# A change to a kernel

A Trainium2 kernel in Tile. Each change is traced through the code before it is run; then its result is given, and at the end why.

## The inputs

From the reference program:

~~~python
D_MODEL = 1024
BATCH = 1
SEQ = 512
DEPTH = 1
CHUNK = 64
N_MEM = 256
EPS = 1e-6
NEG_INF = -1e30
N_NORMS = 6
BRANCH_DIM = D_MODEL // 2
N_BRANCH = 3
HEAD_DIM = 64
A_Q_HEADS = BRANCH_DIM // HEAD_DIM
A_KV_HEADS = 2
A_GROUP = A_Q_HEADS // A_KV_HEADS
A_Q_DIM = A_Q_HEADS * HEAD_DIM
A_KV_DIM = A_KV_HEADS * HEAD_DIM
WINDOW = 128
WINDOW_CHUNKS = WINDOW // CHUNK
ATT_BLOCK = 128
SGU_CHUNK = 128
SGU_GROUPS = 4
SGU_DIM = BRANCH_DIM
SGU_GROUP_DIM = SGU_DIM // SGU_GROUPS
POOL_WINDOWS = (2, 4, 8, 16)
POOL_GROUPS = 4
POOL_DIM = BRANCH_DIM
POOL_GROUP_DIM = POOL_DIM // POOL_GROUPS
IN_SIZES = (A_Q_DIM, A_KV_DIM, A_KV_DIM, SGU_DIM, SGU_DIM, POOL_DIM, N_BRANCH * D_MODEL)
IN_DIM = A_Q_DIM + 2 * A_KV_DIM + 2 * SGU_DIM + POOL_DIM + N_BRANCH * D_MODEL
MEM_HEADS = 4
MEM_HEAD_DIM = 128
MEM_DIM = MEM_HEADS * MEM_HEAD_DIM
D_FF = 4 * D_MODEL
kernel_name = "hybrid_gated_parallel_streaming_trunk"
_drawn_inputs = setup_inputs
def setup_inputs(seed: int = 0) -> dict:
    key = jax.random.key(seed)
    ks = jax.random.split(key, 20)
    f32 = jnp.float32
    def dense(k, shape, fan_in):
        return jax.random.normal(k, shape, f32) * (fan_in ** -0.5)
    return {
        "x": jax.random.normal(ks[0], (BATCH, SEQ, D_MODEL), f32),
        "mem": jax.random.normal(ks[1], (BATCH, N_MEM, D_MODEL), f32),
        "g_norm": 1.0 + 0.1 * jax.random.normal(ks[2], (DEPTH, N_NORMS, D_MODEL), f32),
        "g_mem": 1.0 + 0.1 * jax.random.normal(ks[3], (DEPTH, D_MODEL), f32),
        "w_in": dense(ks[4], (DEPTH, D_MODEL, IN_DIM), D_MODEL),
        "attn_sinks": 0.5 * jax.random.normal(ks[5], (DEPTH, A_Q_HEADS), f32),
        "w_spatial": dense(ks[6], (DEPTH, SGU_GROUPS, SGU_CHUNK, SGU_CHUNK), SGU_CHUNK),
        "b_spatial": 1.0 + 0.1 * jax.random.normal(ks[7], (DEPTH, SGU_GROUPS, SGU_CHUNK), f32),
        "g_sgu": 1.0 + 0.1 * jax.random.normal(ks[8], (DEPTH, SGU_DIM), f32),
        "w_pool": dense(ks[9], (DEPTH, POOL_GROUPS, POOL_GROUP_DIM, POOL_GROUP_DIM), POOL_GROUP_DIM),
        "pool_scale": 1.0 + 0.1 * jax.random.normal(ks[10], (DEPTH, POOL_DIM), f32),
        "w_branch": dense(ks[11], (DEPTH, N_BRANCH, BRANCH_DIM, D_MODEL), BRANCH_DIM),
        "w_out": dense(ks[12], (DEPTH, D_MODEL, D_MODEL), D_MODEL),
        "w_q_mem": dense(ks[13], (DEPTH, D_MODEL, MEM_DIM), D_MODEL),
        "w_kv_mem": dense(ks[14], (DEPTH, D_MODEL, 2 * MEM_DIM), D_MODEL),
        "w_o_mem": dense(ks[15], (DEPTH, MEM_DIM, D_MODEL), MEM_DIM),
        "w_up": dense(ks[16], (DEPTH, D_MODEL, D_FF), D_MODEL),
        "w_down": dense(ks[17], (DEPTH, D_FF, D_MODEL), D_FF),
    }
def setup_inputs(seed=0):
    import zlib
    import numpy as np
    out = dict(_drawn_inputs(seed))
    spreads = {}
    factors = {'attn_sinks': 23.983}
    for name, (base, spread) in spreads.items():
        noise = np.random.default_rng([zlib.crc32(name.encode()), seed]).standard_normal(out[name].shape)
        drawn = base * np.exp(spread * noise) if base else spread * noise
        out[name] = __import__('jax').numpy.asarray(drawn.astype(out[name].dtype))
    for name, factor in factors.items():
        out[name] = (out[name] * factor).astype(out[name].dtype)
    return out
~~~

## The kernel

This version passes the check below. Parts that the changes do not touch are left out, as marked.

~~~python
import math
from contextlib import ExitStack
import numpy as np
import concourse.bass as bass
import concourse.tile as tile
from concourse import mybir
from concourse._compat import with_exitstack
F32 = mybir.dt.float32
F32R = mybir.dt.float32r
AF = mybir.ActivationFunctionType
ALU = mybir.AluOpType
AX = mybir.AxisListType
P = 128
D = 1024
S = 512
NT = S // P
KD = D // P
HALF = 256
M = 256
EPS = 1e-6
NEG = -8e30
NSLOT, NHALF, NBIG = 29, 9, 8
NRING = 6
WARM = 10
LAG = 2
FILL0 = 2
AHEAD = 4
UPK, UP0 = 4, 5
NPAIR = (2, 4, 4, 4)
FIRST = (0, 4, 12, 20, 28)
T_Q = 0
T_K = T_Q + 4
T_V = T_K + 1
T_SV = T_V + 1
T_SU = T_SV + 4
T_PC = T_SU + 4
T_GATE = T_PC + 4
T_BR = T_GATE + 24
T_OUT = T_BR + 12
T_QM = T_OUT + 8
T_KM = T_QM + 4
T_VM = T_KM + 4
T_OM = T_VM + 4
T_UP = T_OM + 4
T_DN = T_UP + 32
START = (T_K, T_V, T_Q)
N_W = T_DN + 32
C_ID, C_MA, C_M0, C_RC = 0, 128, 384, 640
C_N = 672
V_G, V_GM, V_PS = 0, 48, 56
V_N = 60
@with_exitstack
def trunk(ctx: ExitStack, tc: tile.TileContext, xT, xt0, memT, wst, cst, vec, rows, wsp, wpl, out):
    nc = tc.nc
    tn = ctx.enter_context(tc.tile_pool(name="tn", bufs=1))
    per = ctx.enter_context(tc.tile_pool(name="per", bufs=1))
    wp = ctx.enter_context(tc.tile_pool(name="wp", bufs=1))
    sl = ctx.enter_context(tc.tile_pool(name="sl", bufs=1))
    cp = ctx.enter_context(ExitStack())
    pp = cp.enter_context(tc.tile_pool(name="pp", bufs=8, space=bass.MemoryType.PSUM))
    cs = per.tile([P, C_N], F32, name="cs")
    vc = per.tile([P, 64], F32, name="vc")[:, :V_N]
    ident = cs[:, C_ID:C_ID + P]
    ones = tn.tile([P, 1], F32, name="ones")
    mhalf = tn.tile([P, 4], F32, name="mhalf")
    def slot(name, dt=F32, shape=None):
        return sl.tile(shape or [P, S], dt, name=name, tag="slot", bufs=NSLOT)
    late, extra = [], []
    def half(name):
        return late[1].tile([P, HALF], F32, name=name, tag="half", bufs=NHALF)
    def tiny(name, bufs=3):
        return tn.tile([P, 4], F32, name=name, tag=name, bufs=bufs)
    def pair(name, shape=None):
        return slot(name + "h", F32R, shape), slot(name + "l", F32R, shape)
    def pair_of(pool, name):
        return tuple(pool.tile([P, S], F32R, name=name + z, tag="act", bufs=2 * KD) for z in "hl")
    def bank(name="ps"):
        return pp.tile([P, 512], F32, name=name, tag="ps")
    keep = tc.keep_in_program_order
    def mm(*args, **kw):
        keep(nc.tensor.matmul(*args, **kw))
    def turn(o, i):
        keep(nc.tensor.transpose(o, i, ident))
    wdma = {}
    nparts = [0]
    def parts_of(name, shape=None):
        nparts[0] += 1
        more = nparts[0] % (NRING + len(extra))
        pool, n = (extra[more], 1) if more < len(extra) else (wp, NRING)
        return tuple(pool.tile(shape or [P, 1024], F32R, name=f"w{c}{name}", tag=f"w{c}", bufs=n) for c in ("hi", "lo"))
    nraw = [0]
    def wraw(i):
        nraw[0] += 1
        pool = late[0] if len(extra) > 1 and nraw[0] % 2 else wp
        return pool.tile([P, 1024], F32, name=f"wraw{i}", tag="wraw", bufs=2)
    def wtiles(i):
        return wraw(i), *parts_of(i)
    def wtile(i, fence=()):
        raw, hi, lo = wtiles(i)
        wdma[i] = nc.sync.dma_start(raw, wst[i]).ins
        with ExitStack() as c:
            for ins in fence:
                c.enter_context(tc.issue_after(ins))
            split(hi, lo, raw)
        return hi, lo
    def after(i, dst, src):
        with tc.issue_after(wdma[i]):
            nc.sync.dma_start(dst, src)
    def free(ins):
        return ins
    def split(hi, lo, src, order=free):
        return (order(nc.scalar.copy(hi, src)).ins,
                order(nc.vector.tensor_tensor(lo, src, hi.bitcast(F32), op=ALU.subtract)).ins)
    def split_scaled(hi, lo, src, g, order=free):
        order(nc.scalar.activation(hi, src, AF.Identity, scale=g))
        order(nc.vector.scalar_tensor_tensor(lo, src, g, hi.bitcast(F32), op0=ALU.mult, op1=ALU.subtract))
    def mm3(o, a, b, first, last):
        mm(o, lhsT=a[0], rhs=b[0], start=first, stop=False)
        mm(o, lhsT=a[0], rhs=b[1], start=False, stop=False)
        mm(o, lhsT=a[1], rhs=b[0], start=False, stop=last)
    def blk(w, j, n=P):
        return tuple(z[:, j * n:(j + 1) * n] for z in w)
    def cut(act, lo, hi):
        return tuple(z[:, lo:hi] for z in act)
    def halfcut(hf):
        return hf * HALF, (hf + 1) * HALF
    def gemm(w, act, j0, nk, ps, lo=0, hi=S):
        for k in range(nk):
            mm3(ps, blk(w, j0 + k), cut(act[k], lo, hi), k == 0, k == nk - 1)
    def sqacc(sacc, src, first, n, eng=None, order=free):
        if first:
            order(nc.scalar.activation(sacc, src, AF.Square))
        else:
            sq = half("sq") if n == HALF else slot("sq")
            order(nc.scalar.activation(sq, src, AF.Square))
            order((eng or nc.vector).tensor_tensor(sacc, sacc, sq, op=ALU.add))
    class Rstd:
        def __init__(self, sacc, n, dim=D):
            self.t = n // P
            ps = bank()
            for i in range(self.t):
                mm(ps[:, i:i + 1], lhsT=sacc[:, i * P:(i + 1) * P], rhs=ones, start=True, stop=True)
            ms, self.rs = tiny("ms"), tiny("rs", 4)
            nc.vector.tensor_scalar(ms[:, :self.t], ps[:, :self.t], 1.0 / dim, EPS, op0=ALU.mult, op1=ALU.add)
            nc.gpsimd.tensor_tensor(self.rs[:, :self.t], ms[:, :self.t], mhalf[:, :self.t], op=ALU.pow)
        def spread(self):
            ps = bank()
            for i in range(self.t):
                mm(ps[:, i * P:(i + 1) * P], lhsT=self.rs[:, i:i + 1].broadcast_to([P, P]), rhs=ident,
                   start=True, stop=True)
            return ps[:, :self.t * P]
        def copied(self):
            n = self.t * P
            t = half("rb") if n == HALF else slot("rb")
            self.end = nc.vector.tensor_copy(t, self.spread()).ins
            return t
    with ExitStack() as c1:
        a = c1.enter_context(tc.tile_pool(name="a", bufs=1))
        def whole(name, dt=F32, shape=None):
            return a.tile(shape or [P, 4, HALF], dt, name=name, tag="s", bufs=8)
        rows2 = [a.tile([P, 2, S], F32, name=f"xr{i}", tag="wq", bufs=4) for i in range(4)]
# ... lines 162 to 170 left out
        sink = tn.tile([P, 8], F32, name="sink")
# ... lines 172 to 196 left out
        def block(i, w=None, fence=()):
            ps = bank()
            gemm(w or wtile(i, fence), xg, 0, KD, ps)
            return ps
        def scaled(ps, name):
            t = slot(name)
            nc.vector.tensor_tensor(t, ps, rb0, op=ALU.mult)
            return t
# ... lines 205 to 213 left out
        def slot1(name, dt=F32, shape=None):
            return a.tile(shape or [P, S], dt, name=name, tag="slot1", bufs=4)
# ... lines 216 to 224 left out
        def quad(name, dt=F32R):
            return a.tile([P, 4, S], dt, name=name, tag="y", bufs=4)
        yah, yal = quad("yah"), quad("yal")
        nsink = tn.tile([P, 8], F32, name="nsink")
# ... lines 229 to 233 left out
        def products(n):
            ks = max(n - 1, 0) * P
            ps = {(h, bp): bank() for bp in range(2) for h in range(2)}
            for b in range(4):
                for x, y, z in ((0, 0, 0), (0, 1, 1), (1, 0, 2)):
                    for h in range(2):
                        r = slice(h * 64, (h + 1) * 64)
                        mm(ps[h, b // 2][:, b % 2 * 256:(b % 2 + 1) * 256], lhsT=q[b][x][r, n * P:(n + 1) * P],
                           rhs=kk[y][r, ks:ks + 256], start=z == 0, stop=z == 2)
            for h in range(2):
                raws[2 * n + h] = [ps[h, bp] for bp in range(2)]
        def scores(i):
# ... lines 246 to 255 left out
            sk = sink[:, 4 * h:4 * h + 4]
            nc.vector.scalar_tensor_tensor(ng, mx, -0.125, nsink[:, 4 * h:4 * h + 4], op0=ALU.mult, op1=ALU.min)
            maxed[i] = nc.vector.tensor_tensor(es, sk, ng, op=ALU.add).ins
            for b in range(4):
                z = prob[i][:, b, :]
                nc.scalar.activation(z, z, AF.Exp, bias=ng[:, b:b + 1], scale=0.125, accum_out=den[:, b:b + 1])
            exps.append(nc.scalar.activation(es, es, AF.Exp).ins)
            stats[i] = es, den, rd
        def normalised(i):
            es, den, rd = stats[i]
            nc.vector.tensor_tensor(den, den, es, op=ALU.add)
            nc.vector.reciprocal(rd, den)
            for b in range(4):
                z = prob[i][:, b, :]
                nc.scalar.activation(z, z, AF.Identity, scale=rd[:, b:b + 1])
        def turned(i):
            n, h = units[i]
            ptr[i] = tuple(whole(f"t{i}{z}", F32R, [P, 2, S]) for z in "hl")
            for kb in range(2 if n else 1):
                pt = bank()
                for b in range(4):
                    turn(pt[:, b * P:(b + 1) * P], prob[i][:, b, kb * P:(kb + 1) * P])
                ends[i] = split(*(z[:, kb, :] for z in ptr[i]), pt)
        def mixed(i):
            n, h = units[i]
            r = slice(h * 64, (h + 1) * 64)
            ks = max(n - 1, 0)
            po = bank()
            nb = 2 if n else 1
            for kb in range(nb):
                mm3(po, (vh[:, ks + kb, :], vl[:, ks + kb, :]), tuple(z[:, kb, :] for z in ptr[i]), kb == 0, kb == nb - 1)
            po4 = po[r].rearrange("p (b i) -> p b i", b=4)
            split(yah[r, :, n * P:(n + 1) * P], yal[r, :, n * P:(n + 1) * P], po4)
        def fence(j):
            i = j - FILL0 - AHEAD
            if i >= 0:
                return exps[min(i, len(exps) - 1)], maxed[min(i, len(exps) - 1)]
            return qend if j > 1 else (r0.end,)
        ssv = tn.tile([P, NT], F32, name="ssv")
        vn, wsv = [], []
        def vgate(t):
            if not wsv:
                wsv.extend(wtile(T_SV + i, fence(8 + i)) for i in range(4))
            ps = bank()
            for k in range(KD):
                mm3(ps, cut(xg[k], t * P, (t + 1) * P), blk(wsv[k // 2], k % 2, 512), k == 0, k == KD - 1)
            vn.append(ps)
        def vgelu(t):
            gv = slot1(f"gv{t}")
            nc.scalar.activation(gv, vn[t], AF.Gelu_apprx_tanh, scale=r0.rs[:, t:t + 1])
            nc.scalar.activation(slot("sq"), gv, AF.Square, accum_out=ssv[:, t:t + 1])
            vn[t] = gv
        c, u = quad("c", F32), quad("u", F32)
        def into(z, g, i, j):
            nc.vector.tensor_tensor(z[:, g, :], block(i, None, fence(j)), rb0, op=ALU.mult)
# ... lines 311 to 323 left out
        fill = [lambda g=g: into(c, g, T_PC + g, g) for g in range(4)] + [
            lambda g=g: into(u, g, T_SU + g, 4 + g) for g in range(4)] + [lambda t=t: vgate(t) for t in range(NT)]
        for i in range(len(units) + LAG):
            if i == 0:
                for _ in range(FILL0):
                    fill.pop(0)()
            if i < len(units):
                if i % 2 == 0:
                    products(i // 2)
                scores(i)
            if 1 <= i <= len(units):
                normalised(i - 1)
            if i >= LAG:
# ... lines 337 to 365 left out
        def sub(o, p, q):
            nc.vector.tensor_tensor(o, p, q, op=ALU.subtract)
        def add(o, p, q):
            nc.vector.tensor_tensor(o, p, q, op=ALU.add)
        def mul(o, p, q):
            nc.vector.tensor_tensor(o, p, q, op=ALU.mult)
        def each(y):
            return [tuple(z[:, b, :] for z in y) for b in range(4)]
        ys = {0: each((yah, yal))}
        ncr = tn.tile([P, NT], F32, name="nrs")
        nc.vector.tensor_scalar_mul(ncr, r0.rs, -1.0)
        xs = {i: tuple(whole(f"x{i}{z}", F32R) for z in "hl") for i in (5, 7, 6, 3)}
        def quarters(j):
            lo, hi = rows2[j], rows2[2 + j]
            with tc.issue_after(exps[-1]):
                for i in range(2):
                    for r, k in ((lo, 2 * j + i), (hi, 4 + 2 * j + i)):
                        nc.scalar.activation(r[:, i, :], r[:, i, :], AF.Identity, scale=vc[:, V_G + k:V_G + k + 1])
            a0, a1, b0, b1 = lo[:, :, :HALF], lo[:, :, HALF:], hi[:, :, :HALF], hi[:, :, HALF:]
            def cast(i, src, sign=None):
                h, l = (z[:, 2 * j:2 * j + 2, :] for z in xs[i])
                if sign:
                    split_scaled(h, l, src, sign)
                else:
                    split(h, l, src)
# ... lines 391 to 397 left out
            cast(3, b0)
        def block_of(i, j, tb):
            t = slice(tb * P, (tb + 1) * P)
            if i in xs:
                return tuple(z[:, j, t] for z in xs[i])
            hf, k = {1: (0, j), 2: (0, 4 + j), 4: (1, 4 + j)}[i]
            return tuple(z[:, hf * HALF + tb * P:hf * HALF + (tb + 1) * P] for z in xg[k])
        wq, sg, acc, pss = {}, {}, {}, {}
        def quarter(n, ab, of="wq"):
            got = []
            for pp in range(2):
                t = (a.tile([P, 1024], F32, name=f"wq{ab}", tag="wq", bufs=4) if of == "wq" else wraw(f"q{ab}"))
                nc.sync.dma_start(t, wst[T_GATE + 8 * n + 2 * ab + pp])
                got.append(t)
            return got
        def gathered(n):
            wq[0], wq[1] = quarter(n, 0), quarter(n, 1)
        def plus(q, n, ab):
            for pp in range(2):
                nc.gpsimd.dma_start(q[pp], wst[T_GATE + 8 * n + 2 * ab + pp], accum_op=ALU.add)
        def gready(n, i):
# ... lines 419 to 441 left out
            if i == 5:
                plus(wq[0], n, 3)
                plus(wq[1], n, 3)
            if i == 4 and n < 2:
                gathered(n + 1)
            return ws
        GROUP = {1: "y", 6: "y", 7: "y", 4: "y", 5: "z", 3: "z", 2: "x"}
        AT = {1: (0, 0), 2: (0, 0), 6: (0, 1), 3: (0, 1), 7: (1, 1), 4: (1, 0)}
        def gproduct(n, i, ws):
            for tb in range(2):
                g = GROUP[i]
                if i in (1, 5, 2):
                    pss[g, tb] = bank()
                ps = pss[g, tb]
                for j in range(4):
                    x1, w1 = block_of(i, j, tb), cut(ws[j // 2], j % 2 * 512, j % 2 * 512 + 512)
                    for z, (p1, q1) in enumerate(((0, 0), (0, 1), (1, 0))):
                        mm(ps, lhsT=x1[p1], rhs=w1[q1], start=i in (1, 5, 2) and j == 0 and z == 0,
                           stop=j == 3 and z == 2, skip_group_check=i not in (1, 5, 2))
                if i == 5:
                    continue
                hf, cc = AT[i]
                t = 2 * hf + tb
                if i in (1, 6, 7, 4):
                    sg[t, cc] = (slot1 if cc == hf else slot)(f"g{t}{cc}")
# ... lines 467 to 471 left out
                if i == 7:
                    add(z, z, pss["z", tb])
                if i == 3:
                    add(z, z, ps)
                if i in (2, 3, 4, 7):
                    nc.scalar.activation(z, ps if i == 4 else z, AF.Sigmoid, scale=(ncr if cc else r0.rs)[:, t:t + 1])
                    if n == 0:
                        mul(acc[t, cc], acc[t, cc], z)
        def bunit(n, cc, t, ws):
            ps = bank()
            for b in range(4):
                mm3(ps, cut(ys[n][b], t * P, (t + 1) * P), cut(ws[b // 2], b % 2 * 512, b % 2 * 512 + 512), b == 0, b == 3)
            if n == 0:
                acc[t, cc] = slot(f"acc{t}{cc}")
                nc.scalar.copy(acc[t, cc], ps)
            else:
                z = sg[t, cc]
                mul(z, z, ps)
                add(acc[t, cc], acc[t, cc], z)
        def bready(n, cc):
            return [wtile(T_BR + 4 * n + 2 * cc + p) for p in range(2)]
        def spatial():
            yb = quad("ybh"), quad("ybl")
            ys[1] = each(yb)
            for g in range(4):
                ps = bank()
                for n in range(NT):
                    mm(ps[:, n * P:(n + 1) * P], lhsT=vn[n][:, g * P:(g + 1) * P], rhs=wsT[:, g, :], start=True, stop=True)
                t = slot(f"sp{g}")
                nc.vector.tensor_tensor(t.rearrange("p (n i) -> p n i", n=NT), ps.rearrange("p (n i) -> p n i", n=NT),
                                        bsp[:, g:g + 1, :].broadcast_to([P, NT, P]), op=ALU.add)
                mul(t, t, u[:, g, :])
                split(*ys[1][g], t)
        def pooled():
            ps = [bank() for _ in range(4)]
            for g in range(4):
                mm(ps[g], lhsT=wpool[:, g, :], rhs=c[:, g, :], start=True, stop=True)
            yc = quad("ych"), quad("ycl")
            ys[2] = each(yc)
            for g in range(4):
                split_scaled(*ys[2][g], ps[g], vc[:, V_PS + g:V_PS + g + 1])
        mg = []
        def merged(hf):
            if not mg:
                mg.extend(pair(f"mg{k}") for k in range(KD))
            for k in range(0, KD, 2):
                pt = bank()
                for kk2 in range(2):
                    for tb in range(2):
                        turn(pt[:, kk2 * HALF + tb * P:kk2 * HALF + (tb + 1) * P],
                             acc[2 * hf + tb, k // 4][:, (k % 4 + kk2) * P:(k % 4 + kk2 + 1) * P])
                for kk2 in range(2):
                    nc.scalar.copy(cut(mg[k + kk2], *halfcut(hf))[0], pt[:, kk2 * HALF:(kk2 + 1) * HALF])
# ... lines 525 to 529 left out
        G = [1, 5, 2, 6, 7, 4, 3]
        steps = [("B", 0, 0), ("B", 0, 1), ("S",), ("P",)] + [("G", 0, i) for i in G] + [("G", 1, i) for i in G] + [
            ("B", 1, 0), ("B", 1, 1)] + [("G", 2, i) for i in G] + [("E", 0), ("E", 1)]
        got = {}
        def prepare(st):
            if st == ("B", 0, 1):
                quarters(0)
                for t in range(NT):
                    nc.vector.scalar_tensor_tensor(vn[t], vn[t], rsv[:, t:t + 1], gsg, op0=ALU.mult, op1=ALU.mult)
            if st == ("S",):
                quarters(1)
                gathered(0)
            if st[0] == "B":
                return bready(*st[1:])
            if st[0] == "G":
                return gready(*st[1:])
            if st[0] == "E":
                return bready(2, st[1])
        for n in range(-2, len(steps)):
            if n + 2 < len(steps):
                got[n + 2] = prepare(steps[n + 2])
            if n < 0:
                continue
            st = steps[n]
            if st[0] == "B":
                for t in range(NT):
# ... lines 556 to 560 left out
            if st[0] == "G":
                gproduct(*st[1:], got[n])
        e = got[len(steps) - 2], got[len(steps) - 1]
        for t in range(NT):
            for cc in range(2):
# ... lines 566 to 568 left out
    late.append(ctx.enter_context(tc.tile_pool(name="late", bufs=1)))
    extra.append(late[0])
    x, xend = {}, {}
    def gvec(i, k):
        return vc[:, V_G + i * KD + k:V_G + i * KD + k + 1]
    def rstd(ss, name):
        ms, rs = tiny("ms")[:, 0:1], tiny(name, NT)[:, 0:1]
        nc.vector.scalar_tensor_tensor(ms, ss[:, 0:1], EPS, ss[:, 1:2], op0=ALU.add, op1=ALU.add)
        nc.gpsimd.tensor_tensor(rs, ms, mhalf[:, 0:1], op=ALU.pow)
        return rs
    def squares(ss, c, src):
        nc.scalar.activation(slot("sq"), src, AF.Square, scale=1.0 / 32, accum_out=ss[:, c:c + 1])
    def residual(t, ss, yg):
        rs = rstd(ss, "ry")
        for c in range(2):
            xend[t] = nc.vector.scalar_tensor_tensor(x[t][c], yg[c], rs, x[t][c], op0=ALU.mult, op1=ALU.add).ins
    def factor(t):
        ss = tiny("sx")
        for c in range(2):
            squares(ss, c, x[t][c])
        return rstd(ss, "rx")
    def by_channel(hf, dst, gi):
        for k in range(0, KD, 2):
            pt = bank()
            for j in range(2):
                for tb in range(2):
                    turn(pt[:, j * HALF + tb * P:j * HALF + (tb + 1) * P],
                         x[2 * hf + tb][k // 4][:, (k % 4 + j) * P:(k % 4 + j + 1) * P])
            for j in range(2):
                nc.scalar.activation(cut(dst[k + j], *halfcut(hf))[0], pt[:, j * HALF:(j + 1) * HALF], AF.Identity,
                                     scale=gvec(gi, k + j))
            for j in range(2):
                hi, lo = cut(dst[k + j], *halfcut(hf))
                nc.vector.scalar_tensor_tensor(lo, pt[:, j * HALF:(j + 1) * HALF], gvec(gi, k + j), hi.bitcast(F32),
                                               op0=ALU.mult, op1=ALU.subtract)
    with ExitStack() as c2:
        m = c2.enter_context(tc.tile_pool(name="m", bufs=1))
        late.append(m)
        def big(name, dt=F32, shape=None):
            return m.tile(shape or [P, 4, HALF], dt, name=name, tag="big", bufs=NBIG)
# ... lines 609 to 612 left out
        def fetched(k):
            mt[k] = half(f"mt{k}")
            nc.gpsimd.dma_start(mt[k], memT[k * P:(k + 1) * P, :])
        def memory(k):
            if k + 4 < KD:
                fetched(k + 4)
            split_scaled(*mx[k], mt[k], vc[:, V_GM + k:V_GM + k + 1])
            sqacc(ssm, mt[k], k == 0, M, nc.gpsimd)
        for k in range(4):
            fetched(k)
        def grow(name, at):
            g = big(name, F32, [P, 1024])
            nc.gpsimd.dma_start(g, rows[0:1, at:at + 1024].broadcast_to([P, 1024]))
            return g
# ... lines 627 to 629 left out
        def projected(c, t):
            ps = bank()
            for k in range(KD):
                mm3(ps, cut(mg[k], t * P, (t + 1) * P), blk(wout[c, k // 2], k % 2, 512), k == 0, k == KD - 1)
            if c == 0:
                sss[t] = tiny("sy", NT)
            squares(sss[t], c, ps)
            ygs[t, c] = slot("yg") if c else yg0[t // 2][:, t % 2, :]
            mul(ygs[t, c], ps, g1[:, c * 512:(c + 1) * 512])
            if c:
                residual(t, sss[t], (ygs[t, 0], ygs[t, 1]))
# ... lines 641 to 664 left out
        def keys(h):
            ps = bank()
            gemm(wtile(T_KM + h), mx, 0, KD, ps[:, :M], 0, M)
            t = half("kt")
            nc.vector.tensor_tensor(t, ps[:, :M], rbm, op=ALU.mult)
            kend.append(split(*(z[:, h % 2, :] for z in km[h // 2]), t))
# ... lines 671 to 677 left out
        rsc = [tn.tile([P, NT], F32, name=f"rsc{i}") for i in range(2)]
# ... lines 679 to 682 left out
        def act(name, shape=None, dt=F32R):
            return m.tile(shape or [P, S], dt, name=name, tag="act", bufs=2 * KD)
        def queries(*hs):
            w, ps = [wtile(T_QM + h) for h in hs], [bank() for h in hs]
            for k in range(KD):
                for z, p in zip(w, ps):
                    mm3(p, blk(z, k), xm[k], k == 0, k == KD - 1)
            for h, p in zip(hs, ps):
                qm[h] = pair(f"qm{h}")
                qend[h] = split(*qm[h], p)
        def mscores(h):
# ... lines 694 to 697 left out
            for i in range(2):
# ... lines 699 to 703 left out
                for j in range(2):
                    nc.scalar.activation(s[:, j, :], ps[:, j, :], AF.Exp, bias=ng[:, j:j + 1],
                                         scale=rsc[0][:, 2 * i + j:2 * i + j + 1], accum_out=den[:, j:j + 1])
                nc.vector.reciprocal(rd, den)
                mul(s, s, rd.unsqueeze(2).broadcast_to([P, 2, M]))
        def values(t):
            if not wvm:
                wvm.extend(wtile(T_VM + i, ()) for i in range(4))
            ps = bank()
            for k in range(KD):
                mm3(ps, cut(mx[k], t * P, (t + 1) * P), blk(wvm[k // 2], k % 2, 512), k == 0, k == KD - 1)
            vm[t] = pair(f"vm{t}")
            split_scaled(*vm[t], ps, rm.rs[:, t:t + 1])
        def mturned(h):
            for kb in range(2):
                pt = bank()
                for t in range(NT):
                    turn(pt[:, t * P:(t + 1) * P], sx[h][t // 2][:, t % 2, kb * P:(kb + 1) * P])
                ptm[h, kb] = (act(f"p{h}{kb}h"), act(f"p{h}{kb}l")) if h < 2 else pair(f"p{h}{kb}")
                split(*ptm[h, kb], pt)
        def mmixed(h):
            po = bank()
            for kb in range(2):
                mm3(po, cut(vm[kb], h * P, (h + 1) * P), ptm[h, kb], kb == 0, kb == 1)
            om[h] = act(f"om{h}h"), act(f"om{h}l")
            oend[h] = split(*om[h], po)
        values(0)
        for h in range(3):
            queries(h)
        mscores(0)
        mscores(1)
        queries(3)
        wom = {i: wtile(T_OM + i, qend[1 + i // 2]) for i in (0, 2)}
        mscores(2)
        mturned(0)
        mscores(3)
        values(1)
        mturned(1)
        mmixed(0)
        mmixed(1)
        mturned(2)
        mturned(3)
        g3 = grow("g3", 3080)
        xf = [pair(f"xf{k}") for k in range(KD)]
        wom.update({i: wtile(T_OM + i, oend[0]) for i in (1, 3)})
        pso = {}
        def attention(t, p):
            if p == 0:
                pso[t] = [bank() for _ in range(2)]
            for c in range(2):
                for h in range(2 * p, 2 * p + 2):
                    mm3(pso[t][c], cut(om[h], t * P, (t + 1) * P), blk(wom[2 * c + p], h % 2, 512), h == 0, h == 3)
            if p == 0:
                return
            ss, yg = tiny("sy", NT), big(f"yo{t}", F32, [P, 2, S])
            for c in range(2):
                squares(ss, c, pso[t][c])
                mul(yg[:, c, :], pso[t][c], g3[:, c * 512:(c + 1) * 512])
            residual(t, ss, (yg[:, 0, :], yg[:, 1, :]))
        attention(0, 0)
        mmixed(2)
        mmixed(3)
        attention(1, 0)
        attention(0, 1)
        attention(1, 1)
        attention(2, 0)
        attention(2, 1)
        by_channel(0, xf, 4)
        attention(3, 0)
        attention(3, 1)
    with ExitStack() as c3:
        f = c3.enter_context(tc.tile_pool(name="f", bufs=1))
        dr = c3.enter_context(tc.tile_pool(name="dr", bufs=1, space=bass.MemoryType.DRAM))
        rel = {}
        def sub(o, p, q):
            nc.vector.tensor_tensor(o, p, q, op=ALU.subtract)
        def add(o, p, q):
            nc.vector.tensor_tensor(o, p, q, op=ALU.add)
        def relu2(ps, i, lo, hi):
            r, j = divmod(i, 4)
            if r not in rel:
                rel[r] = f.tile([P, 4, S], F32, name=f"r{r}", tag="r", bufs=2)
            z = rel[r][:, j, lo:hi]
            nc.scalar.activation(z, ps[:, :hi - lo], AF.Relu)
            nc.scalar.activation(z, z, AF.Square)
        def whole(name):
            return f.tile([P, 1024], F32, name=name, tag="q", bufs=4)
        qs = {}
        def tiles_of(g, ab):
            n = NPAIR[g] // 2
            at = T_DN + FIRST[g] + (2 * ab[0] + ab[1]) * n
            return range(at, at + n)
        def loads(g, *quarters):
            for ab in quarters:
                qs[g, ab] = []
                for pp, i in enumerate(tiles_of(g, ab)):
                    q = wraw(f"q{ab}") if ab[0] else whole(f"q{ab[0]}{ab[1]}")
                    qs[g, ab].append(q)
                    wdma[i] = nc.sync.dma_start(q, wst[i]).ins
                    if ab == (0, 1):
                        nc.gpsimd.dma_start(q, wst[tiles_of(g, (1, 1))[pp]], accum_op=ALU.add)
        wup = [wtile(T_UP + i, oend[2 + i // 2] if i < 4 else ()) for i in range(UP0)]
        pss = [bank() for _ in range(UPK)]
        for k in range(KD):
            for j in range(UPK):
                mm3(pss[j][:, :HALF], blk(wup[j], k), cut(xf[k], 0, HALF), k == 0, k == KD - 1)
        for i in range(UPK):
            relu2(pss[i], i, 0, HALF)
        by_channel(1, xf, 4)
        for j in range(UPK, UP0):
            ps = bank()
            gemm(wup[j], xf, 0, KD, ps[:, :HALF], 0, HALF)
            relu2(ps, j, 0, HALF)
        loads(0, (0, 0), (0, 1))
        for j in range(UP0):
            ps = bank()
            gemm(wup[j], xf, 0, KD, ps[:, :HALF], HALF, S)
            relu2(ps, j, HALF, S)
        extra.append(f)
        xd = dr.tile([S, D], F32, name="xd")
        for t in range(NT):
            for c in range(2):
                nc.sync.dma_start(xd[t * P:(t + 1) * P, c * 512:(c + 1) * 512], x[t][c])
        rq, rq32 = (tn.tile([P, NT], F32, name=z) for z in ("rq", "rq32"))
        for t in range(NT):
            rx = factor(t)
            nc.vector.tensor_tensor(rq[:, t:t + 1], rx, rx, op=ALU.mult)
        nc.vector.tensor_scalar_mul(rq32, rq, 1.0 / 32)
        cp.close()
        p3 = c3.enter_context(tc.tile_pool(name="p3", bufs=1, space=bass.MemoryType.PSUM))
        def held(name):
            return p3.tile([P, 512], F32, name=name, tag=name)
        def up(i, w):
            ps = held("t0")
            gemm(w, xf, 0, KD, ps)
            relu2(ps, i, 0, S)
        xs = {5: [cut(xf[j], HALF, S) for j in range(4)]}
        def quarters():
            def joined(hf, c, t):
                for j in range(4):
                    h, l = cut(xf[4 * c + j], *halfcut(hf))
                    add(t[:, j, :], h.bitcast(F32), l.bitcast(F32))
                return t
            def room(name, tag, bufs):
                return f.tile([P, 4, HALF], F32, name=name, tag=tag, bufs=bufs)
            def new(i):
                h, l = (f.tile([P, 4, HALF], F32R, name=f"xs{i}{z}", tag="xs", bufs=6) for z in "hl")
                xs[i] = [(h[:, j, :], l[:, j, :]) for j in range(4)]
                return h, l
            a21, a22 = joined(1, 0, room("x21", "s", 2)), joined(1, 1, room("x22", "q", 4))
            sub(a22, a22, a21)
            a11 = joined(0, 0, room("x11", "q", 4))
            sub(a21, a11, a21)
            split(*new(7), a21)
            for j in range(4):
                split(*xs[5][j], a22[:, j, :])
            add(a11, a11, a22)
            split_scaled(*new(6), a11, -1.0)
            for j in range(4):
                for part in cut(xf[4 + j], *halfcut(0)):
                    sub(a11[:, j, :], a11[:, j, :], part.bitcast(F32))
            split(*new(3), a11)
        def two_ready(i):
            w0, w1 = (wraw(T_UP + i + j) for j in range(2))
            for j, w in enumerate((w0, w1)):
                nc.sync.dma_start(w, wst[T_UP + i + j])
            l, r = slice(0, 512), slice(512, 1024)
            got = {}
            def cast(src, *ps):
                for n, p in enumerate(ps):
                    got[p] = cut(part, 512 * (p in (2, 6, 3)), 512 * (p in (2, 6, 3)) + 512)
                at = 512 * (ps[0] == 6)
                split(*(cut(part, at, at + src.shape[-1])), src)
            part = parts_of("u1")
            cast(w0, 1, 2)
            add(w0[:, l], w0[:, l], w1[:, l])
            part = parts_of("u5")
            cast(w0[:, l], 5)
            add(w1[:, l], w1[:, l], w1[:, r])
            add(w0[:, l], w0[:, l], w1[:, r])
            cast(w0[:, l], 6)
            part = parts_of("u7")
            cast(w1, 7, 3)
            add(w0[:, r], w0[:, l], w0[:, r])
            part = parts_of("u4")
            cast(w0[:, r], 4)
            return got
        def two(i, ws):
            r, j = divmod(i, 4)
            if r not in rel:
                rel[r] = f.tile([P, 4, S], F32, name=f"r{r}", tag="r", bufs=2)
            z = rel[r]
            c11, c12, c21, c22 = (z[:, j + c, h * HALF:(h + 1) * HALF] for h in range(2) for c in range(2))
            xa = {1: [cut(xf[k], 0, HALF) for k in range(4)], 2: [cut(xf[4 + k], 0, HALF) for k in range(4)],
                  4: [cut(xf[4 + k], HALF, S) for k in range(4)], **xs}
            y, x2, z5 = (held(n)[:, :HALF] for n in ("v0", "t1", "v1"))
            def one(p, ps):
                first = p in (1, 2, 5)
                for k in range(4):
                    w1, a1 = blk(ws[p], k), xa[p][k]
                    for n, (q1, q2) in enumerate(((0, 0), (0, 1), (1, 0))):
                        mm(ps, lhsT=w1[q1], rhs=a1[q2], start=first and k == 0 and n == 0, stop=k == 3 and n == 2,
                           skip_group_check=not first)
            one(1, y)
            nc.scalar.copy(c11, y)
            one(2, x2)
            add(c11, c11, x2)
            nc.scalar.activation(c11, c11, AF.Relu)
            one(5, z5)
            nc.scalar.copy(c22, z5)
            one(6, y)
            nc.scalar.copy(c12, y)
            one(3, z5)
            add(c12, c12, z5)
            one(7, y)
            add(c22, c22, y)
            def rest():
                one(4, y)
                nc.scalar.activation(c21, y, AF.Relu)
                nc.scalar.activation(z[:, j, :], z[:, j, :], AF.Square)
                nc.scalar.activation(z[:, j + 1, :], z[:, j + 1, :], AF.Relu, scale=-1.0)
                nc.scalar.activation(z[:, j + 1, :], z[:, j + 1, :], AF.Square)
            return rest
        acc, sums = {}, {}
        def halves(g, a):
            n = NPAIR[g]
            r, j = divmod(FIRST[g] + a * n, 4)
            return rel[r][:, j:j + n, :HALF], rel[r][:, j:j + n, HALF:]
        def parts(g, src, name):
            act = tuple(z[:, :NPAIR[g], :] for z in parts_of(f"a{name}", [P, 4, HALF]))
            if name == 6:
                split_scaled(*act, src, -1.0)
            else:
                split(*act, src)
            return act
        def ready(g, i):
            def new(name):
                sums[g, name] = f.tile([P, 4, HALF], F32, name=name, tag="s", bufs=2)[:, :NPAIR[g], :]
                return sums[g, name]
            def plus(ab, of):
                for q, i in zip(qs[g, ab], tiles_of(g, of)):
                    nc.gpsimd.dma_start(q, wst[i], accum_op=ALU.add)
            a0, a1 = halves(g, 0)
            if i == 1:
                first, second = a0, (0, 0)
            if i == 7:
                first, second = new("s3"), (0, 1)
                sub(first, a0, a1)
            if i > 1 and i != 7:
                b0, b1 = halves(g, 1)
            if i == 5:
                first, second = new("s1"), (0, 0)
                sub(first, b1, a1)
            if i == 6:
                first, second = sums[g, "s1"], (0, 0)
            if i == 4:
                first, second = b1, (0, 0)
            if i == 3:
                first, second = sums[g, "s1"], (1, 1)
                sub(first, first, b0)
            if i == 2:
                first, second = b0, (1, 0)
            if i in (2, 3):
                loads(g, second)
            act, ws = parts(g, first, i), []
            if i == 5:
                add(first, first, a0)
            for q in qs[g, second]:
                w = parts_of(f"b{i}")
                split(*w, q)
                ws.append(w)
            if i in (1, 5, 6):
                plus((0, 0), {1: (0, 1), 5: (1, 1), 6: (1, 0)}[i])
            return act, ws
        BANKS = {1: "y", 7: "y", 6: "y", 4: "y", 5: "z", 3: "z", 2: "y"}
        ADDED = {1: ((0, 0, 1), (0, 1, -1)), 7: ((0, 1, 1),), 6: ((0, 1, -1), (1, 1, -1)), 4: ((1, 0, 1),),
                 5: ((1, 1, -1),), 3: ((0, 1, -1),), 2: ((0, 0, 1),)}
        banks = {}
        def product(g, i, act, ws, between=None):
            for tb in range(2):
                if tb and between:
                    between()
                name = BANKS[i] + str(tb)
                new = i in (1, 5, 2)
                if new:
                    banks[name] = held(name)
                ps = banks[name]
                for j in range(NPAIR[g]):
                    w1, w2 = tuple(z[:, j, tb * P:(tb + 1) * P] for z in act), cut(ws[j // 2], j % 2 * 512, j % 2 * 512 + 512)
                    for n, (q1, q2) in enumerate(((0, 0), (0, 1), (1, 0))):
                        mm(ps, lhsT=w1[q1], rhs=w2[q2], start=new and j == 0 and n == 0,
                           stop=j == NPAIR[g] - 1 and n == 2, skip_group_check=not new)
                for hf, c, sign in ADDED[i]:
                    if (hf, c, tb) not in acc:
                        acc[hf, c, tb] = slot(f"c{hf}{c}{tb}")
                        nc.scalar.activation(acc[hf, c, tb], ps, AF.Identity, scale=float(sign))
                    else:
                        (add if sign > 0 else sub)(acc[hf, c, tb], acc[hf, c, tb], ps)
        xt, gy, eh = {}, [], []
        def down(act, ws):
            finish = None
            for t in range(NT):
                hf, tb = divmod(t, 2)
                got, last = [], t == NT - 1
                order = keep if t >= NT - 2 else free
                for lo, hi in ((0, 512), (512, 896), (896, 1024)) if last else ((0, 512), (512, 1024)):
                    n, c = hi - lo, lo // 512
                    ps = held(("v0", "v1", "y0", "y1", "z0", "z1", "t0", "t1", "v0")[2 * t + len(got)])[:, :n]
                    for j in range(4):
                        mm3(ps, cut(act[j], t * P, (t + 1) * P), cut(ws[j], lo, hi), j == 0, j == 3)
                    yv = acc[hf, c, tb][:, lo - 512 * c:hi - 512 * c]
                    if hi == D:
                        gain(got[0], order)
                    order(nc.vector.tensor_tensor(yv, yv, ps, op=ALU.add))
                    s2 = tiny("s2")[:, 0:1]
                    nc.scalar.activation(slot("sq")[:, :n], yv, AF.Square, scale=rq32[:, t:t + 1], accum_out=s2)
                    got.append((lo, hi, yv, slot("yg")[:, :n], s2))
                    if finish and lo == 0:
                        finish()
                finish = ended(t, got, order)
            finish()
        def gain(part, order):
            lo, hi, yv, yg, _ = part
            c = lo // 512
            order(nc.vector.tensor_tensor(yg, yv, gy[c][:, lo - 512 * c:hi - 512 * c], op=ALU.mult))
        def ended(t, got, order):
            rs, rr, ms = tiny("rst", 2)[:, 0:1], tiny("rr", 2)[:, 0:1], tiny("m2")[:, 0:1]
            order(nc.vector.scalar_tensor_tensor(ms, got[0][4], EPS, got[1][4], op0=ALU.add, op1=ALU.add))
            gain(got[1], order)
            if len(got) > 2:
                m2, ms = ms, tiny("m2")[:, 0:1]
                order(nc.vector.tensor_tensor(ms, got[2][4], m2, op=ALU.add))
            nc.gpsimd.tensor_tensor(rs, ms, mhalf[:, 0:1], op=ALU.pow)
            if len(got) > 2:
                gain(got[2], order)
            def finish():
                order(nc.vector.tensor_tensor(rr, rs, rq[:, t:t + 1], op=ALU.mult))
                for lo, hi, yv, yg, _ in got:
                    order(nc.vector.scalar_tensor_tensor(yv, yg, rr, xt[t][:, lo:hi], op0=ALU.mult, op1=ALU.add))
                    if hi % 512 == 0:
                        hf, tb = divmod(t, 2)
                        nc.sync.dma_start(out[t * P:(t + 1) * P, hi - 512:hi], acc[hf, hi // 512 - 1, tb])
            return finish
        steps = [("M", 0, 1), ("U", 5), ("M", 0, 5), ("M", 0, 7), ("M", 0, 6), ("V", 6), ("M", 0, 4), ("M", 0, 3), ("M", 0, 2)]
        for g in range(1, 4):
            u = FIRST[g] + 4
            steps += [("V", u), ("M", g, 1), ("V", u + 2), ("M", g, 7), ("V", u + 4), ("M", g, 5), ("M", g, 6), ("V", u + 6),
                      ("M", g, 4), ("M", g, 3), ("M", g, 2)]
        steps += [("D",)]
        def prepare(st):
            if st[0] == "U":
                return wtile(T_UP + st[1])
            if st[0] == "V":
                return two_ready(st[1])
            if st[0] == "D":
                gy.extend(slot(f"gy{c}") for c in range(2))
                for c in range(2):
                    nc.sync.dma_start(gy[c], rows[0:1, 1032 + c * 512:1032 + (c + 1) * 512].broadcast_to([P, 512]))
                ws = [wtile(T_DN + FIRST[4] + j) for j in range(4)]
                for t in range(NT):
                    xt[t] = whole(f"xt{t}")
                    nc.sync.dma_start(xt[t], xd[t * P:(t + 1) * P, :])
                return ws
            if st[0] == "M":
                g, i = st[1:]
                got = ready(g, i)
                if i == 4 and g < 3:
                    loads(g + 1, (0, 0), (0, 1))
                return got
        got, rest = {}, None
        for n in range(2):
            got[n] = prepare(steps[n])
        for n, st in enumerate(steps):
            if st[0] == "U":
                up(st[1], got.pop(n))
                quarters()
            elif st[0] == "V":
                rest = two(st[1], got.pop(n))
            elif st[0] == "M":
                product(st[1], st[2], *got.pop(n), rest)
                if rest and steps[n - 1][1] >= FIRST[4]:
                    for j in range(2):
                        i = steps[n - 1][1] + j
                        eh.append(pair(f"e{i}"))
                        split(*eh[-1], rel[7][:, i - FIRST[4], :])
                rest = None
            else:
                down(eh, got.pop(n))
            if n + 2 < len(steps):
                got[n + 2] = prepare(steps[n + 2])
def _stationary(w, cols):
    k = w.shape[0] // P
    return [np.ascontiguousarray(w[:, c].reshape(k, P, P).transpose(1, 0, 2)).reshape(P, k * P) for c in cols]
def _stream(w_in, w_branch, w_out, w_q_mem, w_kv_mem, w_o_mem, w_up, w_down):
    r = np.arange
    blocks = lambda o, n: [r(o + i * P, o + (i + 1) * P) for i in range(n)]
    heads = [np.concatenate([r(b * 64, b * 64 + 64), r((4 + b) * 64, (4 + b) * 64 + 64)]) for b in range(4)]
    moving = lambda w: [np.ascontiguousarray(w[2 * i * P:2 * (i + 1) * P].reshape(2, P, 512).transpose(1, 0, 2))
                        .reshape(P, 1024) for i in range(4)]
    two = lambda w, k, c: np.concatenate([w[(k + j) * P:(k + j + 1) * P, c * 512:(c + 1) * 512] for j in range(2)], axis=1)
    t = _stationary(w_in, heads + blocks(512, 2))
    t += moving(w_in[:, 1280:1792])
    t += _stationary(w_in, blocks(768, 4))
    t += _stationary(w_in, blocks(1792, 4))
    for n in range(3):
        w = w_in[:, 2304 + n * D:2304 + (n + 1) * D]
        t += [two(w, 4 * a + 2 * p, c) for a in range(2) for c in range(2) for p in range(2)]
    for n in range(3):
        wb = w_branch[n]
        if n == 0:
            wb = wb[np.concatenate(heads)]
        t += [two(wb, 2 * p, c) for c in range(2) for p in range(2)]
    t += [two(w_out, 2 * p, c) for c in range(2) for p in range(4)]
    t += _stationary(w_q_mem, blocks(0, 4))
    t += _stationary(w_kv_mem, blocks(0, 4))
    t += moving(w_kv_mem[:, 512:])
    t += [two(w_o_mem, 2 * p, c) for c in range(2) for p in range(2)]
    t += _stationary(w_up, blocks(0, 32))
    t += [two(w_down, FIRST[g] + NPAIR[g] * a + 2 * p, c) for g in range(4) for a in range(2) for c in range(2)
          for p in range(NPAIR[g] // 2)]
    t += [w_down[i * P:(i + 1) * P] for i in range(FIRST[4], 32)]
    return np.stack(t)
def _constants():
    c = np.zeros((P, C_N), np.float32)
    c[:, C_ID:C_ID + P] = np.eye(P)
    q = np.arange(P)[:, None] // 64
    k = np.arange(256)[None, :] // 64
    c[:, C_MA:C_MA + 256] = np.where((k <= q + 2) & (k >= q), 0.0, NEG)
    c[:, C_M0:C_M0 + 256] = np.where(k <= q, 0.0, NEG)
    c[:, C_RC:C_RC + 16] = 1.0 / (np.arange(16) + 1.0)
    return c
def kernel(**inputs):
    import concourse.bacc as bacc
    from concourse.bass_utils import run_bass_kernel_spmd
    v = {k: np.asarray(a) for k, a in inputs.items()}
    cols = lambda a: a.reshape(-1, P).T
    w = {k: v[k][0] for k in ("w_in", "w_branch", "w_out", "w_q_mem", "w_kv_mem", "w_o_mem", "w_up", "w_down")}
    arrays = {
        "xT": np.ascontiguousarray(v["x"][0].T),
        "xt0": np.ascontiguousarray(v["x"][0]),
        "memT": np.ascontiguousarray(v["mem"][0].T),
        "wst": _stream(**w),
        "cst": _constants(),
        "vec": np.ascontiguousarray(np.concatenate(
            [cols(v["g_norm"][0]), cols(v["g_mem"][0]), cols(v["pool_scale"][0])], axis=1)),
        "rows": np.concatenate([v["attn_sinks"][0], v["b_spatial"][0].reshape(-1), v["g_sgu"][0],
                                v["g_norm"][0, 5], v["g_norm"][0, 1], v["g_norm"][0, 3]])[None, :],
        "wsp": np.ascontiguousarray(v["w_spatial"][0].transpose(2, 0, 1)),
        "wpl": np.ascontiguousarray(v["w_pool"][0].transpose(1, 0, 2)),
    }
    nc = bacc.Bacc("TRN2", target_bir_lowering=False, num_devices=1)
    args = [nc.dram_tensor(k, a.shape, mybir.dt.from_np(a.dtype), kind="ExternalInput").ap()
            for k, a in arrays.items()]
    args.append(nc.dram_tensor("out", (S, D), F32, kind="ExternalOutput").ap())
    with tile.TileContext(nc) as tc:
        trunk(tc, *args)
    r = run_bass_kernel_spmd(nc, [arrays], core_ids=[0])
    return r.results[0]["out"][None]
~~~

## The check

Each version is built for the chip and then run in the instruction-level simulator with its race detector on. The run must end, and the outputs must be finite and agree with the reference within bounds. A version can fail by a data race, a semaphore race, a deadlock, NaN or inf, wrong values, a read of memory that it has not written, or a refusal by the build. The simulator fills memory that was never written with NaN and refuses most reads of bytes that still belong to an earlier tile. Tile gives a tile its slot at its first write; tiles of one tag take their slots in the order in which the code first writes them, while other ready work may be reordered; a deadlock over slots is found when the kernel is built.

## Change 1, to the kernel above

~~~diff
--- before.py
+++ after.py
@@ -909,6 +909,7 @@
             one(2, x2)
             add(c11, c11, x2)
             nc.scalar.activation(c11, c11, AF.Relu)
+            nc.scalar.activation(c11, c11, AF.Square)
             one(5, z5)
             nc.scalar.copy(c22, z5)
             one(6, y)
@@ -917,12 +918,12 @@
             add(c12, c12, z5)
             one(7, y)
             add(c22, c22, y)
+            nc.scalar.activation(z[:, j + 1, :], z[:, j + 1, :], AF.Relu, scale=-1.0)
+            nc.scalar.activation(z[:, j + 1, :], z[:, j + 1, :], AF.Square)
             def rest():
                 one(4, y)
                 nc.scalar.activation(c21, y, AF.Relu)
-                nc.scalar.activation(z[:, j, :], z[:, j, :], AF.Square)
-                nc.scalar.activation(z[:, j + 1, :], z[:, j + 1, :], AF.Relu, scale=-1.0)
-                nc.scalar.activation(z[:, j + 1, :], z[:, j + 1, :], AF.Square)
+                nc.scalar.activation(c21, c21, AF.Square)
             return rest
         acc, sums = {}, {}
         def halves(g, a):
@@ -981,14 +982,14 @@
         banks = {}
         def product(g, i, act, ws, between=None):
             for tb in range(2):
-                if tb and between:
-                    between()
                 name = BANKS[i] + str(tb)
                 new = i in (1, 5, 2)
                 if new:
                     banks[name] = held(name)
                 ps = banks[name]
                 for j in range(NPAIR[g]):
+                    if between and not tb and j == NPAIR[g] // 2:
+                        between()
                     w1, w2 = tuple(z[:, j, tb * P:(tb + 1) * P] for z in act), cut(ws[j // 2], j % 2 * 512, j % 2 * 512 + 512)
                     for n, (q1, q2) in enumerate(((0, 0), (0, 1), (1, 0))):
                         mm(ps, lhsT=w1[q1], rhs=w2[q2], start=new and j == 0 and n == 0,
@@ -1047,7 +1048,7 @@
         steps = [("M", 0, 1), ("U", 5), ("M", 0, 5), ("M", 0, 7), ("M", 0, 6), ("V", 6), ("M", 0, 4), ("M", 0, 3), ("M", 0, 2)]
         for g in range(1, 4):
             u = FIRST[g] + 4
-            steps += [("V", u), ("M", g, 1), ("V", u + 2), ("M", g, 7), ("V", u + 4), ("M", g, 5), ("M", g, 6), ("V", u + 6),
+            steps += [("V", u), ("M", g, 1), ("V", u + 2), ("M", g, 7), ("M", g, 5), ("V", u + 4), ("M", g, 6), ("V", u + 6),
                       ("M", g, 4), ("M", g, 3), ("M", g, 2)]
         steps += [("D",)]
         def prepare(st):
~~~

### Trace

1. The diff, hunk by hunk.
   - `two`, first part: adds a Square of `c11` in place in SBUF tile `rel[r]` (tag "r", bufs=2).
   - `two`, second part: the Relu (scale -1.0) and Square of `z[:, j + 1, :]` leave `rest` and now follow `add(c22, c22, y)`. `rest` keeps `one(4, y)` on bank "v0", the Relu into `c21`, and a Square of `c21` alone.
   - `product`: `between()` moves from the start of tb=1 to tb=0, j == NPAIR[g] // 2, inside the accumulation on bank y0 or z0.
   - `steps`: for g = 1..3, `("M", g, 5)` and `("V", u + 4)` change places. This moves their `prepare` calls, and with them tags "whi"/"wlo", "wraw", "s", "q" and "r".

2. Squares in `two`. The comprehension has h outer and c inner, so c11 = z[:, j, 0:256], c12 = z[:, j+1, 0:256], c21 = z[:, j, 256:512] and c22 = z[:, j+1, 256:512]. The old Square of `z[:, j, :]` covered c11 and c21. The new ones cover c11 once, after its Relu, and c21 once, after its Relu. The values are the same. The added ACT instruction reads what its ACT neighbour has just written, and Tile generates the semaphore for that tracked pair. All operands are fp32 in SBUF, which ScalarE may read and write.

3. Is `z[:, j + 1, :]` final when the moved Relu runs? c12 is copied from y after `one(6, y)` and gets `add(c12, c12, z5)` after `one(3, z5)`. c22 is copied from z5 after product 5 and gets `add(c22, c22, y)` after `one(7, y)`. Both adds precede the Relu in the code, and `one(4, y)` feeds only c21. The moved pair keeps its values.

4. Does the nested `rest` upset an open accumulation? In `M g 1` the open group is in bank "y0"; `one(4, y)` writes "v0", a different tag and hence another bank. The Trainium skill's PSUM page says that `first_mm` clears bits only in the bank and quadrants written, and `one(4, ...)` starts nothing anyway (p=4 is not in (1, 2, 5)). For g=0, NPAIR is 2, so the call comes at j=1; for g ≥ 1 at j=2. With `not tb` it happens exactly once. `held` rebinds "v0" only at the next V or, after the last V, in `down`, both after `rest`. This placement is sound.

5. Bank order after the swap. Product 5 opens z0/z1 and product 3 adds to them; products 1, 7, 6, 4 share y0/y1 in unchanged order. V uses v0, t1 and v1. The swap therefore crosses no bank, and `acc` sees its terms in the same order.

6. Operand ring. `parts_of` turns over 8 positions: one in each of two extra pools and six in `wp`. A V takes 4, an M with NPAIR 4 takes 1 + 2 = 3. After V u+2, `prepare` of M5 meets the unread u4 of the V (1), M7 (3) and its own 3, giving 7. `prepare` of V u+4 after M7 meets M5: 3 + 4 = 7. `prepare` of V u+6 after V u+4 meets u4 (1), M6 (3) and its own 4, giving exactly 8: positions 0-3 for the V, 4-6 for M6, then 7, 0, 1, 2, which leaves position 3 (u4) alone. No cycle over slots arises.

7. Raw tiles. `two_ready` takes two of the four "wraw" slots and casts them in the same call; `loads` for i = 3 and 2 also feeds splits in its own call. The `qs[g, (0, 0)]` updates still run in the order 1, 5, 6, 4, so the accumulated weights stay right. `s3` then `s1` on tag "s" keep their order as well.

8. Now the activations that `ready` reads. Group 1 under the new list, numbering within the group: 0 V8, 1 M1, 2 V10, 3 M7, 4 M5, 5 V12, 6 M6, 7 V14, 8 M4, 9 M3, 10 M2. The loop executes step n and then `got[n + 2] = prepare(steps[n + 2])`. M5, at position 4, is thus prepared immediately after position 2, V10. In the old list M5 stood at position 5 and was prepared after position 3, M7.

9. Has V10 written everything by then? `rest = two(st[1], got.pop(n))` runs the body and only returns the closure. The closure is called inside `product` of position 3, M7. After position 2, products 1, 2, 5, 6, 3, 7 of V10 have been issued, and product 4 has not. For V10, `divmod(10, 4)` gives r=2, j=2, so rel[2][:, 2, 256:512] is still without a writer.

10. What does `ready(1, 5)` read? `b0, b1 = halves(g, 1)`: FIRST[1] + 4 = 8, r=2, j=0, so b1 = rel[2][:, 0:4, 256:512]. Then `sub(first, b1, a1)` reads all four rows, row 2 included. Row 0 (c21 of V8) was closed in M1's product, and rows 1 and 3 are c22, written in the bodies of V8 and V10. Row 2 is exactly the missing c21.

11. Could the dependency tracking reorder this? Tile records RAW and WAR pairs in the order in which the code traces them. Here the read is traced first and the write of `c21` in `rest` comes later, so the write becomes a WAR successor held behind the read. No schedule supplies the data first. Nor does an older writer under this name exist: `rel[2]` is created in V8, and no earlier instruction touches row 2's upper half. With bufs=2, `rel[2]` takes the slot of `rel[0]`, so those bytes carry the earlier tile's values, which were never written as `rel[2]`.

12. Does another reader fail earlier? Group 0 keeps its list: V6 at position 5 has its `rest` in M 0 4 at position 6, and `ready(1, 1)` reads rel[1] only after position 8. `ready(1, 7)` is prepared after M 1 1 and reads `a0`, `a1` of rel[1] only, complete since the `rest` of V6. In groups 2 and 3 the pattern repeats (V18 before M5 reads rel[4]; V26 before M5 reads rel[6]).

13. Slot turnover of "r": `rel[3]` is first written in V12, after `ready(1, 5)` has issued the last reads of rel[1] (`sub` with a1, `add` with a0). That waits on earlier code only and gives no deadlock.

14. Weighing. The bodies of `gready`, `quarters`, `scores` and others are partly unseen, but they belong to the earlier phases and bear on nothing here. The Square split, the nested `between` and the rings hold. The swap in `steps` brings `ready(g, 5)` ahead of the deferred product 4 of V u+2, and the subtraction reads 256 columns of rel[2] that have no write yet, on every schedule. The build has no slot cycle to find. The forecast is a refused read of bytes not yet written in this tile and still belonging to rel[0]'s.

Verdict before the run: it reads memory that it has not written, or goes out of bounds (chance of passing: 3 in 100).

### Result

The version read memory that it had not written, or went out of bounds.

~~~text
RuntimeError: Attempt to read data for sbuf tensor r2_5079 (id: 835) accessed memory that's potentially conflicting with
  - r0_4371 (line 785, id: 727)
~~~

## Trying a fix

Steps 8 to 11 found it: `r2_5079` (id 835) is rel[2], read by `ready(1, 5)`; `r0_4371` (id 727, line 785) is rel[0], whose slot it took. M5 must be prepared after M7's `between()`, so only the swapped `steps` line returns, for all three groups.

~~~diff
--- before.py
+++ after.py
@@ -1049,5 +1049,5 @@
         for g in range(1, 4):
             u = FIRST[g] + 4
-            steps += [("V", u), ("M", g, 1), ("V", u + 2), ("M", g, 7), ("M", g, 5), ("V", u + 4), ("M", g, 6), ("V", u + 6),
+            steps += [("V", u), ("M", g, 1), ("V", u + 2), ("M", g, 7), ("V", u + 4), ("M", g, 5), ("M", g, 6), ("V", u + 6),
                       ("M", g, 4), ("M", g, 3), ("M", g, 2)]
         steps += [("D",)]
~~~

M5 is again prepared after the M7 step, whose product issues `rest` of V u+2, so all four rows of b1 are written before the subtraction. Tile requests return to the passing kernel's order. The split squares and the nested `one(4, y)` stay; the latter enters an open group on y0 or z0 but writes v0, whose vector readers wait on nothing in that group. The remaining risk is an ordering effect of that nesting, judged small. Chance of passing: 94 in 100.

The patched version passed the check.

The patch cures the fault: `ready(g, 5)` is again traced after the closure that writes `c21`. The run bears out the order and accepts the Square split and nested `between()` together; neither was tested alone, nor was the patched version run on a chip. It gives up the swap, hence M5 before V u+4. Calling `rest` of V u+2 before the `prepare` call could keep the swap, at the cost of that nesting.

## Why change 1 failed

The deciding rule is that a preparation's reads must be traced after every deferred write they depend on; tracking cannot move a read behind a write that the code makes later. The refusal of an earlier tile's bytes comes from the check and the message, which does not name the reader; the `sub` is the likely one. Before the change, M7's product stood before this preparation. By the code a chip would be harmed: product 5 would use old contents. Not run.

The trace in hindsight. The forecast was right, by the real cause. Steps 8 to 11 decided it.

Step 1 is false where it says that `between()` falls "on bank y0 or z0". In the failing version the M steps that directly follow a V are 4, 1, 7 and 6, all "y" in `BANKS`, so it is always y0. The patched version restores M5 behind V u+4, so there z0 occurs too, as the try's forecast says. Step 4's conclusion is unaffected. Step 7 counts an update of `qs[g, (0, 0)]` at 4; `ready` calls `plus` for 1, 5 and 6 only, and 4 only reads the result. The order of these is unchanged, so the weights stay right.

The patched version keeps the Square split and the nested `between()`, so the check accepts those, but not the swap. The failing run stopped at the read and did not show groups 2 and 3. No deciding step rested on left-out lines.

To carry over. When steps are reordered in a loop that prepares operands two steps ahead, compare the trace position of each preparation's reads with the last deferred write, such as a closure called inside a later product, and not with the step that returned it.
